# A change to a kernel

A Trainium2 kernel in Tile for eight cores. Each change is traced through the code before it is run; then its result is given, and at the end why.

## The inputs

From the reference program:

~~~python
D_MODEL = 1024
BATCH = 1
SEQ = 256
DEPTH = 2
N_META = 16
D_MIX = D_MODEL
POOL_WIDTH = D_MIX // 4
POOL_WINDOWS = (2, 4, 8, 16)
POOL_GROUP = POOL_WIDTH // len(POOL_WINDOWS)
CONV_WIDTH = D_MIX // 4
CONV_K = 3
GLA_WIDTH = D_MIX // 2
GLA_HEADS = 4
GLA_DV = GLA_WIDTH // GLA_HEADS
GLA_DK = GLA_DV // 2
GLA_KW = GLA_HEADS * GLA_DK
GLA_GATE_RANK = 16
GLA_TAU = 16.0
GLA_CHUNK = 64
D_FF = 2816
FFN_RESID = 0.5
EPS = 1e-6
PROJ_SIZES = (POOL_WIDTH, CONV_WIDTH, CONV_WIDTH, CONV_WIDTH, GLA_KW, GLA_KW, GLA_WIDTH, GLA_GATE_RANK, GLA_WIDTH)
D_PROJ = sum(PROJ_SIZES)
kernel_name = 'hymba_pool_conv_gla_macaron_block'
_drawn_inputs = setup_float32
def setup_float32(seed: int = 0) -> dict:
    key = jax.random.key(0)
    ks = jax.random.split(key, 22)
    f32 = jnp.float32
    nrm = lambda k, shape, s: jax.random.normal(k, shape, f32) * s
    gain = lambda k, shape: 1.0 + 0.02 * jax.random.normal(k, shape, f32)
    return {
        'x': nrm(ks[0], (BATCH, SEQ, D_MODEL), 1.0),
        'meta': nrm(ks[1], (N_META, D_MODEL), 1.0),
        'ffn1_pre': gain(ks[2], (DEPTH, D_MODEL)),
        'ffn1_post': gain(ks[3], (DEPTH, D_MODEL)),
        'ffn1_wg': nrm(ks[4], (DEPTH, D_MODEL, D_FF), D_MODEL ** -0.5),
        'ffn1_wu': nrm(ks[5], (DEPTH, D_MODEL, D_FF), D_MODEL ** -0.5),
        'ffn1_wd': nrm(ks[6], (DEPTH, D_FF, D_MODEL), D_FF ** -0.5),
        'mix_pre': gain(ks[7], (DEPTH, D_MODEL)),
        'mix_post': gain(ks[8], (DEPTH, D_MODEL)),
        'w_in': nrm(ks[9], (DEPTH, D_MODEL, D_PROJ), D_MODEL ** -0.5),
        'pool_w': nrm(ks[10], (DEPTH, len(POOL_WINDOWS), POOL_GROUP, POOL_GROUP), POOL_GROUP ** -0.5),
        'pool_scale': gain(ks[11], (DEPTH, POOL_WIDTH)),
        'conv_w': nrm(ks[12], (DEPTH, CONV_K, CONV_WIDTH), CONV_K ** -0.5),
        'gla_w2': nrm(ks[13], (DEPTH, GLA_GATE_RANK, GLA_KW), GLA_GATE_RANK ** -0.5),
        'gla_b2': nrm(ks[14], (DEPTH, GLA_KW), 0.01),
        'gla_norm': gain(ks[15], (DEPTH, GLA_WIDTH)),
        'w_out': nrm(ks[16], (DEPTH, D_MIX, D_MODEL), D_MIX ** -0.5),
        'ffn2_pre': gain(ks[17], (DEPTH, D_MODEL)),
        'ffn2_post': gain(ks[18], (DEPTH, D_MODEL)),
        'ffn2_wg': nrm(ks[19], (DEPTH, D_MODEL, D_FF), D_MODEL ** -0.5),
        'ffn2_wu': nrm(ks[20], (DEPTH, D_MODEL, D_FF), D_MODEL ** -0.5),
        'ffn2_wd': nrm(ks[21], (DEPTH, D_FF, D_MODEL), D_FF ** -0.5),
    }
def setup_float32(seed=0):
    import zlib
    import numpy as np
    out = dict(_drawn_inputs(seed))
    spreads = {}
    factors = {'ffn1_post': 3.232,
     'mix_post': 2.691,
     'pool_scale': 12.181,
     'gla_b2': 8.0,
     'gla_norm': 13.593,
     'ffn2_pre': 4.072,
     'ffn2_post': 16.417}
    for name, (base, spread) in spreads.items():
        noise = np.random.default_rng([zlib.crc32(name.encode()), seed]).standard_normal(out[name].shape)
        drawn = base * np.exp(spread * noise) if base else spread * noise
        out[name] = __import__('jax').numpy.asarray(drawn.astype(out[name].dtype))
    for name, factor in factors.items():
        out[name] = (out[name] * factor).astype(out[name].dtype)
    return out
def setup_inputs():
    return {k: jnp.asarray(v).astype(jnp.bfloat16) for k, v in setup_float32(0).items()}
~~~

## The kernel

This version passes the check below. Parts that the changes do not touch are left out, as marked.

~~~python
import bisect
import heapq
import numpy as np
import concourse.bass as bass
from concourse import mybir
BF = mybir.dt.bfloat16
F32 = mybir.dt.float32
AF = mybir.ActivationFunctionType
OP = mybir.AluOpType
GROUPS = [list(range(8))]
EPS = 1e-6
D = 1024
T = 17
NH = 8 * T
C = 68
HID = 352
MT = [(0, 128), (128, 128), (256, 96)]
def input_shard_spec():
    c8 = ("core_a", "core_b", "hbm")
    c4 = ("core_a", "core_b")
    return {
        "ffn1_wg": (None, None, c8), "ffn1_wu": (None, None, c8), "ffn1_wd": (None, c8, None),
        "ffn2_wg": (None, None, c8), "ffn2_wu": (None, None, c8), "ffn2_wd": (None, c8, None),
        "pool_w": (None, c4, "hbm", None), "pool_scale": (None, c4),
        "conv_w": (None, None, c8), "gla_w2": (None, None, c4), "gla_b2": (None, c4),
        "gla_norm": (None, c8),
    }
class Sched:
    def __init__(self):
        self.ops, self.lw, self.rd, self.avail = [], {}, {}, {}
    def op(self, eng, dur, fn, r=(), w=(), lat=0.13, early=0.0, fill=None):
        eng = eng if isinstance(eng, tuple) else (eng,)
        i = len(self.ops)
        deps, t0 = set(), 0.0
        for k in r:
            if k in self.lw:
                deps.add(self.lw[k])
            t0 = max(t0, self.avail.get(k, 0.0))
        for k in w:
            if k in self.lw:
                deps.add(self.lw[k])
            deps.update(self.rd.get(k, ()))
        deps.discard(i)
        for k in w:
            self.lw[k] = i
            self.rd[k] = []
        for k in r:
            self.rd.setdefault(k, []).append(i)
        self.nm = getattr(self, "nm", {})
        self.nm[i] = "_".join(str(x) for x in list(w)[0]) if w and isinstance(list(w)[0], tuple) else ""
        self.ops.append((eng, dur, fn, deps, lat, t0, early, fill))
# ... lines 52 to 59 left out
        start, on = [0.0] * n, [None] * n
# ... lines 61 to 86 left out
    def run(self, tries=24):
# ... lines 88 to 102 left out
        self.end, start, on = best
        print("model end", self.end)
        for i in sorted(range(n), key=lambda i: start[i]):
            if ops[i][1] == 0.8:
                print("SEND", start[i], self.nm[i])
        order = sorted((start[i] - ops[i][6], start[i], i) for i in range(n))
        pe_t = 0.9
        for _, st, i in order:
            o = ops[i]
            if on[i] == "pe":
                if o[7] is not None and st - pe_t > 0.12:
                    o[7](st - pe_t - 0.05)
                pe_t = st + o[1]
            o[2](on[i])
def kernel(tc, ins, outs):
    nc = tc.nc
    out = outs[0]
    pid_s = nc.sync.partition_id()
    pid_v = nc.vector.partition_id()
    V, S, G = nc.vector, nc.scalar, nc.gpsimd
    def bc(ap, n):
        return ap.unsqueeze(2).to_broadcast([ap.shape[0], ap.shape[1], n])
    sel_np = np.zeros((8, C, 2, 2 * T), np.float32)
# ... lines 126 to 138 left out
    with contextlib.ExitStack() as es:
        cst = es.enter_context(tc.sbuf_pool(name="cst", bufs=1))
        wts = es.enter_context(tc.sbuf_pool(name="wts", bufs=1))
        exb = es.enter_context(tc.sbuf_pool(name="exb", bufs=1))
        wk = es.enter_context(tc.sbuf_pool(name="wk", bufs=1))
        ps = es.enter_context(tc.psum_pool(name="ps", bufs=1))
        sd = Sched()
        A_, V_, P_, G_ = "act", "dve", "pe", "pool"
        last_pe = [None]
        gate_on = [False]
        class PEW:
            def __getattr__(self, n):
                f = getattr(nc.tensor, n)
                def g(*a, **k):
                    i = f(*a, **k)
                    last_pe[0] = i
                    return i
                return g
        PE = PEW()
        sync_dep = mybir.DependencyInfo(mybir.DependencyClass.Sync, mybir.DependencyReason.DATA)
        def load(key, dur, q, out_, in_, r=(), gated=True):
            def fn(e):
                with nc.allow_non_contiguous_dma(reason="weight slices"):
                    d = q.dma_start(out=out_, in_=in_)
                if gated and last_pe[0] is not None:
                    tc.add_manual_dep(d.ins, last_pe[0].ins.name, sync_dep, reason="pace the weight stream")
            sd.op(G_, dur, fn, r, [key], lat=2.0 if gated else 0.3, early=3.0 if gated else 2.0)
        xt = [cst.tile([C, D], BF, name=f"x{j}") for j in range(4)]
        gb = {}
        for n in ("ffn1_pre", "ffn1_post", "mix_pre", "mix_post", "ffn2_pre", "ffn2_post"):
            gb[n] = cst.tile([128, 2, 8], BF, name="gb_" + n)
        S.preload_act_table_set("natural_log_exp_and_others")
        nc.sync.dma_start(out=xt[0][16:C, :], in_=ins["x"][0, 0:C - 16, :])
        nc.sync.dma_start(out=xt[0][0:16, :], in_=ins["meta"][:, :])
        nc.sync.dma_start(out=xt[1][:], in_=ins["x"][0, C - 16:2 * C - 16, :])
        nc.gpsimd.dma_start(out=gb["ffn1_pre"][:], in_=ins["ffn1_pre"][:, :].rearrange("l (p k) -> p l k", k=8))
        W = {}
        def load_gu(f, l, n, gated=True):
            t = W[f, n, l] = wts.tile([128, 8, HID], BF, name=f"{f}{n}{l}")
            src = ins[f"{f}_{n}"][l, :, :].rearrange("(p k) n -> p k n", k=8)
            for hf in range(2):
                load((f, n, l, hf), 1.1, nc.sync, t[:, 4 * hf:4 * hf + 4], src[:, 4 * hf:4 * hf + 4], gated=gated)
        def load_wd(f, l, gated=True):
            t = W[f, "wd", l] = wts.tile([128, 3, D], BF, name=f"{f}wd{l}")
            for m, (o, n) in enumerate(MT):
                load((f, "wd", l, m), 0.75, nc.sync, t[0:n, m, :], ins[f"{f}_wd"][l, o:o + n, :], gated=gated)
        def load_ffn(f, l):
            load_gu(f, l, "wg")
            load_gu(f, l, "wu")
            load_wd(f, l)
        def load_mix(l):
            t = W["win", l] = wts.tile([128, 8, 512], BF, name=f"win{l}")
            gl = W["wgl", l] = wts.tile([128, 8, 16], BF, name=f"wgl{l}")
            w2 = W["w2", l] = wts.tile([16, 64], BF, name=f"w2{l}")
            sc = W["scb", l] = wts.tile([128, 8], BF, name=f"scb{l}")
            pw = W["pw", l] = wts.tile([32, 64], BF, name=f"pw{l}")
            wo = W["wo", l] = wts.tile([128, D], BF, name=f"wo{l}")
            wp = W["wp", l] = wts.tile([64, D], BF, name=f"wp{l}")
            src = ins["w_in"][l, :, :].rearrange("(p k) n -> p k n", k=8)
            hd = pid_s // 2
            par = pid_s % 2
            load(("wgl", l), 0.45, nc.sync, gl[:], src[:, :, 2048:2064])
            load(("w2", l), 0.1, nc.sync, w2[:], ins["gla_w2"][l, :, :])
            load(("scb", l, 0), 0.1, nc.sync, sc[64:128, 0:1], ins["gla_b2"][l, :].unsqueeze(1))
            load(("scb", l, 1), 0.1, nc.sync, sc[0:64, 1:2], ins["gla_norm"][l, :].unsqueeze(1))
            load(("scb", l, 1), 0.1, nc.sync, sc[0:64, 2:3], ins["pool_scale"][l, :].unsqueeze(1))
            load(("scb", l, 2), 0.1, nc.sync, sc[64:96, 3:6], ins["conv_w"][l, :, :].rearrange("k c -> c k"))
            load(("pw", l), 0.1, nc.sync, pw[:], ins["pool_w"][l, 0, :, :])
            load(("wp", l), 0.4, nc.sync, wp[:], ins["w_out"][l, bass.ds(hd * 64, 64), :])
            segs = [
                (2, 256, 64, 2064 + pid_s * 64),
                (0, 0, 64, 1024 + hd * 64), (0, 64, 64, 1280 + hd * 64),
                (1, 128, 64, 1536 + pid_s * 64), (1, 192, 64, 1536 + hd * 128 + 64 - par * 64),
                (3, 384, 32, 512 + pid_s * 32), (3, 416, 32, 768 + pid_s * 32),
                (3, 448, 32, 256 + pid_s * 32), (3, 480, 32, pid_s * 32),
            ]
            for (m, o, n, c) in segs:
                load(("win", l, m), 0.73 if n == 64 else 0.45, nc.sync, t[:, :, o:o + n], src[:, :, bass.ds(c, n)])
            load(("wo", l), 0.2, nc.sync, wo[0:64, :], ins["w_out"][l, bass.ds(512 + pid_s * 64, 64), :])
            load(("wo", l), 0.2, nc.sync, wo[64:96, :], ins["w_out"][l, bass.ds(256 + pid_s * 32, 32), :])
        load_gu("ffn1", 0, "wg", False)
        load_gu("ffn1", 0, "wu", False)
        load(("x", 2), 0.4, nc.sync, xt[2][:], ins["x"][0, 2 * C - 16:3 * C - 16, :], gated=False)
        load(("x", 3), 0.4, nc.sync, xt[3][:], ins["x"][0, 3 * C - 16:4 * C - 16, :], gated=False)
        load_wd("ffn1", 0, False)
        sel = cst.tile([C, 2, 2 * T], F32, name="sel")
        load("sel0", 0.2, nc.sync, sel[:], sel_d[bass.ds(pid_s, 1), :, :, :].rearrange("o a b c -> (o a) b c"), gated=False)
        for n in ("ffn1_post", "mix_pre", "mix_post", "ffn2_pre", "ffn2_post"):
            load(("gb", n), 0.1, nc.sync, gb[n][:], ins[n][:, :].rearrange("l (p k) -> p l k", k=8), gated=False)
        load_mix(0)
        load_ffn("ffn2", 0)
        invc = cst.tile([128, 2, NH], F32, name="invc")
        load("invc", 0.2, nc.sync, invc[96:128], inv_d[bass.ds(pid_s, 1), :, :, :].rearrange("o a b c -> (o a) b c"))
        load_ffn("ffn1", 1)
        load_mix(1)
        load_ffn("ffn2", 1)
        identf = cst.tile([128, 128], F32, name="identf")
        ident = cst.tile([128, 128], BF, name="ident")
        G.memset(identf[:], 1.0)
        G.affine_select(out=identf[:], in_=identf[:], compare_op=OP.is_equal, fill=0.0, base=0,
                        pattern=[[-1, 128]], channel_multiplier=1)
        V.tensor_copy(ident[:], identf[:])
        ones = cst.tile([128, 128], BF, name="ones")
        V.memset(ones[:], 1.0)
        onesf = cst.tile([128, NH], F32, name="onesf")
        V.memset(onesf[:], 1.0)
        mask = cst.tile([C, C], F32, name="mask")
        G.memset(mask[:], 1.0)
        G.affine_select(out=mask[:], in_=mask[:], compare_op=OP.is_ge, fill=0.0, base=0,
                        pattern=[[1, C]], channel_multiplier=-1)
        epst = cst.tile([128, 1], F32, name="epst")
        V.memset(epst[:], EPS)
        hlf = cst.tile([128, 1], F32, name="hlf")
        V.memset(hlf[:], float(np.log(0.5)))
        gain = gb
        wrm = cst.tile([128, 256], BF, name="wrm")
        V.memset(wrm[:], 1.0)
        selb = cst.tile([C, 2, 2 * T], BF, name="selb")
        n_sub = 6
        big = {h: exb.tile([128, 8 * D], BF, name=f"big{h}") for h in range(2)}
        fib = {h: big[h][0:T].rearrange("p (r d) -> p r d", d=D) for h in range(2)}
        def early(h, i):
            return big[h][:, 64 * T * i:64 * T * (i + 1)].rearrange("p (r f) -> p r f", f=8 * T)
        rsb, agb = {}, {}
        for s_ in range(n_sub):
            for h in range(2):
                rsb[s_, h] = early(h, 2 * s_) if s_ < 3 else exb.tile([128, 8, 8 * T], BF, name=f"rs{s_}{h}")[:]
                if s_ < n_sub - 1:
                    agb[s_, h] = early(h, 2 * s_ + 1) if s_ < 3 else exb.tile([128, 8, 8 * T], BF, name=f"ag{s_}{h}")[:]
        act0 = {h: exb.tile([128, 8, 8 * T], BF, name=f"a0{h}")[:] for h in range(2)}
        shared = [t[:] for t in big.values()] + [rsb[s_, h] for s_ in range(3, n_sub) for h in range(2)] + [agb[s_, h] for s_ in range(3, n_sub - 1) for h in range(2)]
        hres = {h: cst.tile([128, 8, T], F32, name=f"h{h}") for h in range(2)}
        gu = [ps.tile([128, 512], F32, name=f"gu{i}") for i in range(3)]
        dnb = [ps.tile([128, 512], F32, name=f"dn{i}") for i in range(3)]
        smb = ps.tile([128, 512], F32, name="smb")
        stb = ps.tile([128, 512], F32, name="stb")
        snd = {h: wk.tile([128, 8, 8, T], BF, name=f"snd{h}") for h in range(2)}
        hT = {h: wk.tile([128, 3, NH], BF, name=f"hT{h}") for h in range(2)}
        sg = {(h, m): wk.tile([128, NH], F32, name=f"sg{h}{m}") for h in range(2) for m in range(3)}
        sqt = {h: wk.tile([128, 8, T], BF, name=f"sq{h}") for h in range(2)}
        t1t = {h: wk.tile([128, 8, T], F32, name=f"t1{h}") for h in range(2)}
        hgt = {h: wk.tile([128, 8, T], F32, name=f"hg{h}") for h in range(2)}
        abt = {h: wk.tile([128, 8, T], BF, name=f"ab{h}") for h in range(2)}
        rt = {h: wk.tile([128, T], F32, name=f"r{h}") for h in range(2)}
        ant = [wk.tile([128, D], BF, name=f"an{i}") for i in range(2)]
        junk = wk.tile([C, D], BF, name="junk")
        junk2 = wk.tile([C, D], BF, name="junk2")
        woff = nc.vector.snap((pid_v * 0 + 2) << (pid_v // 2))
        def act(out_, in_, func, n, r, w, **kw):
            ps_src = any(k in ("sm", "st") or k[0] in ("gu", "Gt", "U", "dn") for k in r)
            sd.op(A_, (0.07 if ps_src else 0.115) + n * 0.0007 + (0.09 if "bias" in kw else 0.0),
                  lambda e: S.activation(out_, in_, func, **kw), r, w, lat=0.15)
        def dve(n, r, w, fn):
            sd.op(V_, 0.07 + n * 0.00104, lambda e: fn(), r, w, lat=0.13)
        def tt(out_, a, b, o, n, r, w):
            dve(n, r, w, lambda: V.tensor_tensor(out=out_, in0=a, in1=b, op=o))
        def cp(out_, in_, n, r, w, eng=(A_, V_)):
            sd.op(eng, 0.08 + n * 0.0009, lambda e: S.copy(out_, in_) if e == A_ else V.tensor_copy(out_, in_), r, w)
        def mm(cols, n, r, w, fn, fill=None):
            sd.op(P_, n * (0.002 + cols * 0.0005), lambda e: fn(), r, w, lat=0.2, fill=fill)
        def warm(ap):
            def f(gap):
                for _ in range(int(gap / 0.3)):
                    PE.matmul(ap, ones[:], wrm[:], start=True, stop=True)
            return f
        def rstd(out_, src, n, cnt, r, w, np_=128, half=False):
            act(out_, src, AF.Ln, n, r, w, scale=1.0 / cnt, bias=epst[:np_, 0:1])
            act(out_, out_, AF.Exp, n, w, w, scale=-0.5, **(dict(bias=hlf[:np_, 0:1]) if half else {}))
        with tc.collective(replica_groups=GROUPS, shared_outs=shared, sems=24) as cc:
            sem_i = [0]
            def next_sem():
                s_ = cc.sems[sem_i[0]]
                sem_i[0] += 1
                return s_
            def send(dst, src, r, w, **kw):
                sem = next_sem()
                def fn(e):
                    inc = cc.remote_dma_broadcast_einops(dst, src, remote_sem=sem, **kw)
                    cc.wait_inc(sem, inc, acquire=[dst])
                sd.op(G_, 0.8, fn, r, w, lat=0.7)
            def first_norm(h):
                for j in (2 * h, 2 * h + 1):
                    ss = wk.tile([C, 1], F32, name=f"ss0{j}")
                    an = ant[j % 2][0:C]
                    if j % 2 == 0:
                        act(junk[:], xt[j][:], AF.Square, D + 200, [("x", j)], ["junk", ("ss", j)], accum_out=ss[:])
                    else:
                        dve(D, [("x", j)], ["junk2", ("ss", j)], lambda j=j, ss=ss: V.tensor_tensor_reduce(
                            out=junk2[:], in0=xt[j][:], in1=xt[j][:], scale=1.0, scalar=0.0, op0=OP.mult, op1=OP.add, accum_out=ss[:]))
                    rstd(ss[:], ss[:], 1, D, [("ss", j)], [("ss", j)], C)
                    dve(D // 2, [("ss", j), ("x", j)], [("an", j % 2)], lambda an=an, j=j, ss=ss: V.tensor_scalar(
                        out=an, in0=xt[j][:], scalar1=ss[:, 0:1], scalar2=None, op0=OP.mult))
                    pt = gu[j % 2][:].bitcast(BF)[:, 0:8 * C].rearrange("p (k t) -> p k t", k=8)
                    anv = an.rearrange("t (p k) -> t k p", k=8)
                    def tr(pt=pt, anv=anv):
                        for k in range(8):
                            PE.transpose(pt[:, k, :], anv[:, k, :], ident[:C, :C])
                    mm(128, 8, [("an", j % 2), "ident"], [("gu", j % 2)], tr, warm(gu[j % 2][:, 0:256]))
                    dst = act0[h].rearrange("p r (k t) -> p k r t", t=T)
                    tt(act0[h][:, 4 * (j % 2):4 * (j % 2) + 4].rearrange("p r (k t) -> p r k t", t=T),
                       pt.rearrange("p k (r t) -> p r k t", t=T),
                       gain["ffn1_pre"][:, 0, :].unsqueeze(1).unsqueeze(3).to_broadcast([128, 4, 8, T]),
                       OP.mult, 8 * C, [("gu", j % 2)], [("a0", h, j % 2)])
            def first_res(h):
                ph = smb[:, 0:8 * T].rearrange("p (k t) -> p k t", t=T)
                def f():
                    for k in range(8):
                        for jj in range(2):
                            xv = xt[2 * h + jj][:].rearrange("t (p k) -> t k p", k=8)
                            PE.matmul(ph[:, k, :], xv[:, k, :], selb[:, jj, 0:T], start=(jj == 0), stop=(jj == 1))
                mm(64, 16, [("x", 2 * h), ("x", 2 * h + 1), "sel"], ["sm"], f)
                cp(hres[h][:], ph, 8 * T, ["sm"], [("h", h)], V_)
            def scatter(s, h, banks):
                for i, (b, ks) in enumerate(banks):
                    pd = dnb[b][:, 0:3 * NH].rearrange("p (k n) -> p k n", n=NH)
                    o = snd[h][:, :, ks[0]:ks[-1] + 1, :].rearrange("p r k t -> p k r t")
                    i_ = pd[:, 0:len(ks), :].rearrange("p k (r t) -> p k r t", t=T)
                    cp(o, i_, len(ks) * NH, [("dn", b)], [("snd", h, b)])
                send(rsb[s, h], snd[h][:].rearrange("p r k t -> p r (k t)"), [("snd", h, b) for b in range(3)],
                     [("rs", s, h)], rearrange="R p S f -> S p R f")
            KS = ((0, 1, 2), (3, 4, 5), (6, 7))
            def finish(s, h, post, l, pre, lp):
                pff = smb[:, 0:8 * T]
                pf = pff.rearrange("p (k t) -> p k t", t=T)
                sq, t1, hg, ab, r = sqt[h], t1t[h], hgt[h], abt[h], rt[h]
                n = 8 * T
                def f():
                    for q in range(8):
                        PE.matmul(pff, ident[:], rsb[s, h][:, q], start=(q == 0), stop=(q == 7))
                mm(NH, 8, [("rs", s, h), "ident"], ["sm"], f, warm(smb[:, 0:256]))
                act(sq[:], pf, AF.Square, n, ["sm"], [("sq", h)])
                tt(t1[:], pf, bc(gain[post][:, l, :], T), OP.mult, n, ["sm", ("gb", post)], [("t1", h)])
                def stats():
                    for k in range(8):
                        PE.matmul(stb[:, 0:T], ones[:], sq[:, k, :], start=(k == 0), stop=(k == 7))
                mm(40, 8, [("sq", h)], ["st"], stats, warm(stb[:, 0:256]))
                rstd(r[:], stb[:, 0:T], T, D, ["st"], [("r", h)], half=post != "mix_post")
                rb = r[:].unsqueeze(1).to_broadcast([128, 8, T])
                tt(t1[:], t1[:], rb, OP.mult, n, [("t1", h), ("r", h)], [("t1", h)])
                if pre is None:
                    tt(ab[:], t1[:], hres[h][:], OP.add, n, [("t1", h), ("h", h)], [("ab", h)])
                    pt = smb[:].bitcast(BF)[0:T, 0:D].rearrange("t (k p) -> t k p", k=8)
                    def tr():
                        for k in range(8):
                            PE.transpose(pt[:, k, :], ab[:, k, :], ident[:])
                    mm(64, 8, [("ab", h)], ["sm"], tr)
                    fin = ant[h][0:T]
                    cp(fin.rearrange("t (p k) -> t k p", k=8), pt, D, ["sm"], [("fin", h)])
                    send(fib[h], fin, [("fin", h)], [("fib", h)], repeat="R p f -> S p R f")
                    def wr(e):
                        if h == 0:
                            nc.sync.dma_start(out=out[0, 0:1, :], in_=fib[0][16:17, 0, :])
                            nc.sync.dma_start(out=out[0, 1:120, :].rearrange("(r i) d -> i r d", i=T), in_=fib[0][:, 1:8, :])
                        else:
                            nc.sync.dma_start(out=out[0, 120:256, :].rearrange("(r i) d -> i r d", i=T), in_=fib[1])
                    sd.op("sp", 0.1, wr, [("fib", h)], [])
                    return
                tt(hres[h][:], t1[:], hres[h][:], OP.add, n, [("t1", h)], [("h", h)])
                act(sq[:], hres[h][:], AF.Square, n, [("h", h)], [("sq", h)])
                tt(hg[:], hres[h][:], bc(gain[pre][:, lp, :], T), OP.mult, n, [("h", h), ("gb", pre)], [("hg", h)])
                mm(40, 8, [("sq", h)], ["st"], stats, warm(stb[:, 0:256]))
                rstd(r[:], stb[:, 0:T], T, D, ["st"], [("r", h)])
                tt(ab[:], hg[:], rb, OP.mult, n, [("hg", h), ("r", h)], [("ab", h)])
                send(agb[s, h], ab[:].rearrange("p k t -> p (k t)"), [("ab", h)], [("ag", s, h)],
                     repeat="R p f -> S p R f")
            def rhs_of(src):
                v = src.rearrange("p r (k t) -> p k r t", t=T)
                return lambda k: v[:, k]
            def split(ap):
                return ap.rearrange("p (r t) -> p r t", t=T)
            gi = [0]
            def next_gu():
                gi[0] += 1
                return gi[0] % 3
            def ffn(s, h, src, keys, f, l, first=False):
                rhs = rhs_of(src)
                bs = [next_gu() for _ in MT]
                pg = [gu[b][:, 0:2 * NH].rearrange("p (i n) -> p i n", i=2) for b in bs]
                def g_or_u(m, i, w):
                    o, n = MT[m]
                    def f_():
                        for k in range(8):
                            PE.matmul(split(pg[m][:n, i, :]), W[f, w, l][:, k, o:o + n], rhs(k), start=(k == 0), stop=(k == 7))
                    mm(NH, 8, keys + [(f, w, l, 0), (f, w, l, 1)], [("gu", bs[m])] + ([("U", bs[m])] if i else [("Gt", bs[m])]), f_, None if i else warm(gu[bs[m]][:, 0:256]))
                def silu(m):
                    o, n = MT[m]
                    b = bs[m]
                    e_ = sg[h, m][:n]
                    ek = ("sg", h, m)
                    act(e_, pg[m][:n, 0, :], AF.Exp, NH, [("Gt", b)], [ek], scale=-1.0)
                    dve(NH // 2, [ek], [ek], lambda: V.tensor_scalar(out=e_, in0=e_, scalar1=1e18, scalar2=None, op0=OP.min))
                    act(e_, e_, AF.Ln, NH, [ek], [ek], bias=onesf[:n, 0:1])
                    act(e_, e_, AF.Exp, NH, [ek], [ek], scale=-1.0)
                    tt(e_, e_, pg[m][:n, 0, :], OP.mult, NH, [ek, ("Gt", b)], [ek])
                    tt(hT[h][:n, m, :], e_, pg[m][:n, 1, :], OP.mult, NH, [ek, ("U", b), ("gu", b)], [("hT", h, m)])
                if first:
                    for i, w in enumerate(("wg", "wu")):
                        for m in range(3):
                            g_or_u(m, i, w)
                    for m in range(3):
                        silu(m)
                else:
                    for m in range(3):
                        for i, w in enumerate(("wg", "wu")):
                            g_or_u(m, i, w)
                        silu(m)
                wdv = W[f, "wd", l][:].rearrange("q m (p k) -> q m k p", k=8)
                for m, (_, n) in enumerate(MT):
                    for b, ks in enumerate(KS):
                        def f_(m=m, n=n, b=b, ks=ks):
                            for i, k in enumerate(ks):
                                PE.matmul(dnb[b][:, i * NH:i * NH + NH], wdv[:n, m, k, :], hT[h][:n, m, :],
                                          start=(m == 0 and i == 0), stop=(m == 2 and i == len(ks) - 1))
                        mm(NH, len(ks), [("hT", h, m), (f, "wd", l, m)], [("dn", b)], f_, None if m else warm(dnb[b][:, 0:256]))
                scatter(s, h, list(enumerate(KS)))
            def prep_mix(l):
                sc = cst.tile([128, 8], F32, name=f"sc{l}")
                W["sc", l] = sc
                dve(2, [("scb", l, 0)], [("sc", l)], lambda: V.tensor_copy(sc[64:128, 0:1], W["scb", l][64:128, 0:1]))
                dve(2, [("scb", l, 1)], [("sc1", l)], lambda: V.tensor_copy(sc[0:64, 1:3], W["scb", l][0:64, 1:3]))
                dve(2, [("scb", l, 2)], [("sc2", l)], lambda: V.tensor_copy(sc[64:96, 3:6], W["scb", l][64:96, 3:6]))
                gT = dnb[0][:].bitcast(BF)[0:16, 0:1024].rearrange("q (k p) -> q k p", k=8)
                def f1():
                    for k in range(8):
                        PE.transpose(gT[:, k, :], W["wgl", l][:, k, :], ident[:])
                mm(64, 8, [("wgl", l), "ident"], [("dn", 0)], f1)
                gTs = ant[0][0:16].rearrange("q (k p) -> q k p", k=8)
                cp(gTs, gT, 1024, [("dn", 0)], [("an", 0)])
                pl = dnb[1][:].rearrange("p (k n) -> p k n", k=8)
                def f2():
                    for k in range(8):
                        PE.matmul(pl[:, k, :], gTs[:, k, :], W["w2", l][:], start=True, stop=True)
                mm(64, 8, [("an", 0), ("w2", l)], [("dn", 1)], f2)
                cp(W["win", l][:, :, 320:384], pl, 512, [("dn", 1)], [("wing", l)])
                pT = dnb[2][:].bitcast(BF)[0:64, 0:32]
                mm(64, 1, [("pw", l)], [("dn", 2)], lambda: PE.transpose(pT, W["pw", l][:], ident[:32, :32]))
                pTs = ant[1][0:64, 0:32]
                dve(32, [("dn", 2), ("sc1", l)], [("an", 1)],
                    lambda: V.tensor_scalar(out=pTs, in0=pT, scalar1=sc[0:64, 2:3], scalar2=None, op0=OP.mult))
                for hf in range(2):
                    pp = dnb[hf][0:32, :]
                    mm(512, 1, [("an", 1), ("wp", l)], [("dn", hf)], lambda pp=pp, hf=hf: PE.matmul(
                        pp, pTs, W["wp", l][:, 512 * hf:512 * hf + 512], start=True, stop=True))
                    cp(W["wo", l][96:128, 512 * hf:512 * hf + 512], pp, 512, [("dn", hf)], [("wop", l, hf)])
            mst = {}
            def mix_state(l):
                if l:
                    mst[l] = mst[0]
                    return
                mst[l] = dict(
                    b=cst.tile([128, 2 * NH], F32, name=f"b{l}"),
                    kT=cst.tile([128, 2 * NH], BF, name=f"kT{l}"),
                    vt=cst.tile([C, 4, 128], BF, name=f"vt{l}"),
                    z=cst.tile([128, 2 + 2 * NH], F32, name=f"z{l}"),
                    cs=cst.tile([128, 16 + 2 * NH], F32, name=f"cs{l}"),
                )
                V.memset(mst[l]["z"][64:96, 0:2], 0.0)
                V.memset(mst[l]["cs"][96:128, 0:16], 0.0)
            mxt = {}
            def mtile(h, name, shape, dt):
                if (h, name) not in mxt:
                    mxt[h, name] = wk.tile(shape, dt, name=f"m_{name}{h}")
                return mxt[h, name]
            def mixer(s, h, src, keys, l):
                rhs = rhs_of(src)
                st_ = mst[l]
                win, sc = W["win", l], W["sc", l]
                t0 = h * NH
                def proj(m, extra=[]):
                    b = next_gu()
                    p = gu[b][:, 0:NH]
                    def f():
                        for k in range(8):
                            PE.matmul(split(p), win[:, k, 128 * m:128 * m + 128], rhs(k), start=(k == 0), stop=(k == 7))
                    mm(NH, 8, keys + [("win", l, m)] + extra, [("gu", b)], f, warm(gu[b][:, 0:256]))
                    return p, ("gu", b)
                def K(n):
                    return ("m", h, n)
                mT = mtile(h, "mT", [128, NH], BF)
                pc, pck = proj(2, [("wing", l)])
                ab = mtile(h, "ab", [128, NH], F32)
# ... lines 520 to 563 left out
                def fv():
                    for c in range(2):
                        PE.transpose(pvt[:, c, :], vT[:, C * c:C * c + C], ident[:])
# ... lines 567 to 577 left out
                    def f(c=c, ci=ci, psc=psc):
                        for j in range(ci + 1):
                            PE.matmul(psc[:, j, :], kts[c][:, C * j:C * j + C], qs[:, C * c:C * c + C], start=True, stop=True)
# ... lines 581 to 585 left out
                    def f(c=c, ci=ci, sct=sct):
                        for j in range(ci + 1):
                            PE.matmul(po[:, C * c:C * c + C], st_["vt"][:, j, :], sct[:, j, :], start=(j == 0), stop=(j == ci))
# ... lines 589 to 598 left out
                tt(mT[64:96], cv[64:96], pd[64:96], OP.mult, NH, [K("cv"), pdk], [K("mT1")])
                csk = [("cs", l, 0)] if h else []
                dve(2 * NH, [pdk] + csk, [("cs", l, h)], lambda: V.tensor_tensor_scan(
                    out=cs[96:128, 16 + t0:16 + t0 + NH], data0=onesf[96:128, 0:NH], data1=pd[96:128],
                    initial=(0.0 if h == 0 else cs[96:128, 15 + t0:16 + t0]), op0=OP.mult, op1=OP.add))
                tt(cv[96:128], cs[96:128, 16 + t0:16 + t0 + NH], cs[96:128, bass.ds(16 + t0 - woff, NH)], OP.subtract,
                   NH, csk + [("cs", l, h)], [K("pl")])
                tt(cv[96:128], cv[96:128], invc[96:128, h, :], OP.mult, NH, [K("pl"), "invc"], [K("pl")])
                tt(mT[96:128], cv[96:128], pd[96:128], OP.subtract, NH, [K("pl"), pdk], [K("mT2")])
                osq = mtile(h, "osq", [128, NH], BF)
                pok = [K("po0"), K("po1"), ("dn", 2)]
                act(osq[:], po, AF.Square, NH, pok, [K("osq")])
                tt(eg[:], eg[:], po[0:64], OP.mult, NH, pok + [K("eg")], [K("eg")])
                pst = stb[0:64, 0:NH]
                mm(NH, 1, [K("osq")], ["st"], lambda: PE.matmul(pst, ones[:, 0:64], osq[:], start=True, stop=True))
                lr = mtile(h, "lr", [64, NH], F32)
                rstd(lr[:], pst, NH, 128, ["st"], [K("lr")], 64)
                tt(mT[0:64], eg[:], lr[:], OP.mult, NH, [K("eg"), K("lr")], [K("mT0")])
                wov = W["wo", l][:].rearrange("q (p k) -> q k p", k=8)
                for b_, ks in enumerate(KS):
                    def f(b_=b_, ks=ks):
                        for i, k in enumerate(ks):
                            PE.matmul(dnb[b_][:, i * NH:i * NH + NH], wov[:, k, :], mT[:], start=True, stop=True)
                    mm(NH, len(ks), [K("mT0"), K("mT1"), K("mT2"), ("wop", l, 0), ("wop", l, 1), ("wo", l)], [("dn", b_)], f, warm(dnb[b_][:, 0:256]))
                scatter(s, h, list(enumerate(KS)))
            sd.avail[("x", 0)] = 2.7
            sd.avail[("x", 1)] = 3.3
            for l in range(2):
                mix_state(l)
            first_norm(0)
            dve(10, ["sel0"], ["sel"], lambda: V.tensor_copy(selb[:], sel[:]))
            first_norm(1)
            def src_of(s, h):
                if s == 0:
                    return act0[h], [("a0", h, q) for q in range(2)]
                return agb[s - 1, h], [("ag", s - 1, h)]
            for l in range(2):
                s = 3 * l
                for h in range(2):
                    a_, ks_ = src_of(s, h)
                    ffn(s, h, a_, ks_, "ffn1", l, first=(s == 0 and h == 0))
                    if s == 0:
                        first_res(h)
                    finish(s, h, "ffn1_post", l, "mix_pre", l)
                    if h == 0 and l == 0:
                        prep_mix(0)
                for h in range(2):
                    a_, ks_ = src_of(s + 1, h)
                    mixer(s + 1, h, a_, ks_, l)
                    finish(s + 1, h, "mix_post", l, "ffn2_pre", l)
                for h in range(2):
                    a_, ks_ = src_of(s + 2, h)
                    ffn(s + 2, h, a_, ks_, "ffn2", l)
                    if l == 0:
                        finish(s + 2, h, "ffn2_post", l, "ffn1_pre", 1)
                        if h == 0:
                            prep_mix(1)
                    else:
                        finish(s + 2, h, "ffn2_post", l, None, None)
            E_ = mybir.EngineType
            with tc.manual_schedule(engines={E_.PE, E_.Activation, E_.DVE, E_.Pool, E_.SP}):
                sd.run()
~~~

## The check

Each version is built for the chip and then run in the instruction-level simulator with its race detector on. The run must end, and the outputs must be finite and agree with the reference within bounds. A version can fail by a data race, a semaphore race, a deadlock, NaN or inf, wrong values, a read of memory that it has not written, or a refusal by the build. The simulator fills memory that was never written with NaN and refuses most reads of bytes that still belong to an earlier tile. Tile gives a tile its slot at its first write; tiles of one tag take their slots in the order in which the code first writes them, while other ready work may be reordered; a deadlock over slots is found when the kernel is built.

## Change 1, to the kernel above

~~~diff
--- before.py
+++ after.py
@@ -111,7 +111,7 @@
             o = ops[i]
             if on[i] == "pe":
                 if o[7] is not None and st - pe_t > 0.12:
-                    o[7](st - pe_t - 0.05)
+                    o[7]((st - pe_t - 0.05) * (2.6 if st < 9 else 1))
                 pe_t = st + o[1]
             o[2](on[i])
 def kernel(tc, ins, outs):
@@ -162,7 +162,7 @@
                     d = q.dma_start(out=out_, in_=in_)
                 if gated and last_pe[0] is not None:
                     tc.add_manual_dep(d.ins, last_pe[0].ins.name, sync_dep, reason="pace the weight stream")
-            sd.op(G_, dur, fn, r, [key], lat=2.0 if gated else 0.3, early=3.0 if gated else 2.0)
+            sd.op(G_, dur, fn, r, [key] + ([("ffn1", key[1], 0, key[3])] if key[0] == "ffn2" and key[2] == 1 else []), lat=2.0 if gated else 0.3, early=3.0 if gated else 2.0)
         xt = [cst.tile([C, D], BF, name=f"x{j}") for j in range(4)]
         gb = {}
         for n in ("ffn1_pre", "ffn1_post", "mix_pre", "mix_post", "ffn2_pre", "ffn2_post"):
@@ -174,12 +174,12 @@
         nc.gpsimd.dma_start(out=gb["ffn1_pre"][:], in_=ins["ffn1_pre"][:, :].rearrange("l (p k) -> p l k", k=8))
         W = {}
         def load_gu(f, l, n, gated=True):
-            t = W[f, n, l] = wts.tile([128, 8, HID], BF, name=f"{f}{n}{l}")
+            t = W[f, n, l] = W["ffn1", n, 0] if (f, l) == ("ffn2", 1) else wts.tile([128, 8, HID], BF, name=f"{f}{n}{l}")
             src = ins[f"{f}_{n}"][l, :, :].rearrange("(p k) n -> p k n", k=8)
             for hf in range(2):
                 load((f, n, l, hf), 1.1, nc.sync, t[:, 4 * hf:4 * hf + 4], src[:, 4 * hf:4 * hf + 4], gated=gated)
         def load_wd(f, l, gated=True):
-            t = W[f, "wd", l] = wts.tile([128, 3, D], BF, name=f"{f}wd{l}")
+            t = W[f, "wd", l] = W["ffn1", "wd", 0] if (f, l) == ("ffn2", 1) else wts.tile([128, 3, D], BF, name=f"{f}wd{l}")
             for m, (o, n) in enumerate(MT):
                 load((f, "wd", l, m), 0.75, nc.sync, t[0:n, m, :], ins[f"{f}_wd"][l, o:o + n, :], gated=gated)
         def load_ffn(f, l):
@@ -231,7 +231,6 @@
         load("invc", 0.2, nc.sync, invc[96:128], inv_d[bass.ds(pid_s, 1), :, :, :].rearrange("o a b c -> (o a) b c"))
         load_ffn("ffn1", 1)
         load_mix(1)
-        load_ffn("ffn2", 1)
         identf = cst.tile([128, 128], F32, name="identf")
         ident = cst.tile([128, 128], BF, name="ident")
         G.memset(identf[:], 1.0)
@@ -267,6 +266,8 @@
                     agb[s_, h] = early(h, 2 * s_ + 1) if s_ < 3 else exb.tile([128, 8, 8 * T], BF, name=f"ag{s_}{h}")[:]
         act0 = {h: exb.tile([128, 8, 8 * T], BF, name=f"a0{h}")[:] for h in range(2)}
         shared = [t[:] for t in big.values()] + [rsb[s_, h] for s_ in range(3, n_sub) for h in range(2)] + [agb[s_, h] for s_ in range(3, n_sub - 1) for h in range(2)]
+        rgb = {(s_, h): exb.tile([128, 8, T], F32, name=f"rg{s_}{h}") for s_ in (1, 2, 4) for h in range(2)}
+        shared += [t[:] for t in rgb.values()]
         hres = {h: cst.tile([128, 8, T], F32, name=f"h{h}") for h in range(2)}
         gu = [ps.tile([128, 512], F32, name=f"gu{i}") for i in range(3)]
         dnb = [ps.tile([128, 512], F32, name=f"dn{i}") for i in range(3)]
@@ -280,7 +281,16 @@
         hgt = {h: wk.tile([128, 8, T], F32, name=f"hg{h}") for h in range(2)}
         abt = {h: wk.tile([128, 8, T], BF, name=f"ab{h}") for h in range(2)}
         rt = {h: wk.tile([128, T], F32, name=f"r{h}") for h in range(2)}
-        ant = [wk.tile([128, D], BF, name=f"an{i}") for i in range(2)]
+        ant = [wk.tile([64, D], BF, name=f"an{i}") for i in range(2)]
+        ust = {(h, m): wk.tile([128, NH], F32, name=f"us{h}{m}") for h in range(2) for m in range(3)}
+        gst = {(h, m): wk.tile([128, NH], F32, name=f"gs{h}{m}") for h in range(2) for m in range(3)}
+        t1g = {h: wk.tile([128, 8, T], F32, name=f"t1g{h}") for h in range(2)}
+        hgp = {h: wk.tile([128, 8, T], F32, name=f"hgp{h}") for h in range(2)}
+        R0 = {h: wk.tile([128, NH], F32, name=f"R0{h}") for h in range(2)}
+        dgt = [wk.tile([C, C], F32, name=f"dg{j}") for j in range(2)]
+        GG = {s_: cst.tile([128, 8], F32, name=f"GG{s_}") for s_ in (1, 2, 4)}
+        PREP = {0: ("ffn1_post", 0, "mix_pre", 0), 1: ("mix_post", 0, "ffn2_pre", 0), 2: ("ffn2_post", 0, "ffn1_pre", 1),
+                3: ("ffn1_post", 1, "mix_pre", 1), 4: ("mix_post", 1, "ffn2_pre", 1)}
         junk = wk.tile([C, D], BF, name="junk")
         junk2 = wk.tile([C, D], BF, name="junk2")
         woff = nc.vector.snap((pid_v * 0 + 2) << (pid_v // 2))
@@ -304,37 +314,33 @@
         def rstd(out_, src, n, cnt, r, w, np_=128, half=False):
             act(out_, src, AF.Ln, n, r, w, scale=1.0 / cnt, bias=epst[:np_, 0:1])
             act(out_, out_, AF.Exp, n, w, w, scale=-0.5, **(dict(bias=hlf[:np_, 0:1]) if half else {}))
-        with tc.collective(replica_groups=GROUPS, shared_outs=shared, sems=24) as cc:
+        with tc.collective(replica_groups=GROUPS, shared_outs=shared, sems=30) as cc:
             sem_i = [0]
             def next_sem():
                 s_ = cc.sems[sem_i[0]]
                 sem_i[0] += 1
                 return s_
-            def send(dst, src, r, w, **kw):
+            def send(dst, src, r, w, dur=0.8, **kw):
                 sem = next_sem()
                 def fn(e):
                     inc = cc.remote_dma_broadcast_einops(dst, src, remote_sem=sem, **kw)
                     cc.wait_inc(sem, inc, acquire=[dst])
-                sd.op(G_, 0.8, fn, r, w, lat=0.7)
+                sd.op(G_, dur, fn, r, w, lat=0.7)
             def first_norm(h):
                 for j in (2 * h, 2 * h + 1):
                     ss = wk.tile([C, 1], F32, name=f"ss0{j}")
-                    an = ant[j % 2][0:C]
-                    if j % 2 == 0:
-                        act(junk[:], xt[j][:], AF.Square, D + 200, [("x", j)], ["junk", ("ss", j)], accum_out=ss[:])
-                    else:
-                        dve(D, [("x", j)], ["junk2", ("ss", j)], lambda j=j, ss=ss: V.tensor_tensor_reduce(
-                            out=junk2[:], in0=xt[j][:], in1=xt[j][:], scale=1.0, scalar=0.0, op0=OP.mult, op1=OP.add, accum_out=ss[:]))
                     rstd(ss[:], ss[:], 1, D, [("ss", j)], [("ss", j)], C)
-                    dve(D // 2, [("ss", j), ("x", j)], [("an", j % 2)], lambda an=an, j=j, ss=ss: V.tensor_scalar(
-                        out=an, in0=xt[j][:], scalar1=ss[:, 0:1], scalar2=None, op0=OP.mult))
+                    dg = dgt[j % 2]
+                    dve(40, [("ss", j), "ident"], [("dg", j % 2)], lambda ss=ss, dg=dg: V.tensor_scalar(
+                        out=dg[:], in0=identf[0:C, 0:C], scalar1=ss[:, 0:1], scalar2=None, op0=OP.mult))
+                    mm(300, 1, [("dg", j % 2)], ["st"], lambda dg=dg: PE.matmul(stb[:, 0:C], onesf[0:C, 0:128], dg[:], start=True, stop=True))
+                    cp(R0[h][:, C * (j % 2):C * (j % 2) + C], stb[:, 0:C], C, ["st"], [("R", 0, h, j % 2)])
                     pt = gu[j % 2][:].bitcast(BF)[:, 0:8 * C].rearrange("p (k t) -> p k t", k=8)
-                    anv = an.rearrange("t (p k) -> t k p", k=8)
-                    def tr(pt=pt, anv=anv):
+                    xv = xt[j][:].rearrange("t (p k) -> t k p", k=8)
+                    def tr(pt=pt, xv=xv):
                         for k in range(8):
-                            PE.transpose(pt[:, k, :], anv[:, k, :], ident[:C, :C])
-                    mm(128, 8, [("an", j % 2), "ident"], [("gu", j % 2)], tr, warm(gu[j % 2][:, 0:256]))
-                    dst = act0[h].rearrange("p r (k t) -> p k r t", t=T)
+                            PE.transpose(pt[:, k, :], xv[:, k, :], ident[:C, :C])
+                    mm(128, 8, [("x", j), "ident"], [("gu", j % 2)], tr, warm(gu[j % 2][:, 0:256]))
                     tt(act0[h][:, 4 * (j % 2):4 * (j % 2) + 4].rearrange("p r (k t) -> p r k t", t=T),
                        pt.rearrange("p k (r t) -> p r k t", t=T),
                        gain["ffn1_pre"][:, 0, :].unsqueeze(1).unsqueeze(3).to_broadcast([128, 4, 8, T]),
@@ -367,6 +373,9 @@
                         PE.matmul(pff, ident[:], rsb[s, h][:, q], start=(q == 0), stop=(q == 7))
                 mm(NH, 8, [("rs", s, h), "ident"], ["sm"], f, warm(smb[:, 0:256]))
                 act(sq[:], pf, AF.Square, n, ["sm"], [("sq", h)])
+                defer = s in GG
+                if defer:
+                    tt(t1g[h][:], pf, bc(GG[s][:], T), OP.mult, n, ["sm", ("GG", s)], [("t1g", h)])
                 tt(t1[:], pf, bc(gain[post][:, l, :], T), OP.mult, n, ["sm", ("gb", post)], [("t1", h)])
                 def stats():
                     for k in range(8):
@@ -374,6 +383,11 @@
                 mm(40, 8, [("sq", h)], ["st"], stats, warm(stb[:, 0:256]))
                 rstd(r[:], stb[:, 0:T], T, D, ["st"], [("r", h)], half=post != "mix_post")
                 rb = r[:].unsqueeze(1).to_broadcast([128, 8, T])
+                if defer:
+                    tt(t1g[h][:], t1g[h][:], rb, OP.mult, n, [("t1g", h), ("r", h)], [("t1g", h)])
+                    tt(ab[:], t1g[h][:], hgp[h][:], OP.add, n, [("t1g", h), ("hgp", h)], [("ab", h)])
+                    send(agb[s, h], ab[:].rearrange("p k t -> p (k t)"), [("ab", h)], [("ag", s, h)],
+                         repeat="R p f -> S p R f")
                 tt(t1[:], t1[:], rb, OP.mult, n, [("t1", h), ("r", h)], [("t1", h)])
                 if pre is None:
                     tt(ab[:], t1[:], hres[h][:], OP.add, n, [("t1", h), ("h", h)], [("ab", h)])
@@ -395,12 +409,22 @@
                     return
                 tt(hres[h][:], t1[:], hres[h][:], OP.add, n, [("t1", h)], [("h", h)])
                 act(sq[:], hres[h][:], AF.Square, n, [("h", h)], [("sq", h)])
-                tt(hg[:], hres[h][:], bc(gain[pre][:, lp, :], T), OP.mult, n, [("h", h), ("gb", pre)], [("hg", h)])
-                mm(40, 8, [("sq", h)], ["st"], stats, warm(stb[:, 0:256]))
-                rstd(r[:], stb[:, 0:T], T, D, ["st"], [("r", h)])
-                tt(ab[:], hg[:], rb, OP.mult, n, [("hg", h), ("r", h)], [("ab", h)])
-                send(agb[s, h], ab[:].rearrange("p k t -> p (k t)"), [("ab", h)], [("ag", s, h)],
-                     repeat="R p f -> S p R f")
+                if defer:
+                    mm(40, 8, [("sq", h)], ["st"], stats)
+                    rr = wk.tile([128, T], F32, name=f"rr{s}{h}")
+                    rstd(rr[:], stb[:, 0:T], T, D, ["st"], [("rr", s, h)])
+                    send(rgb[s, h][:], rr[:], [("rr", s, h)], [("R", s + 1, h, 0), ("R", s + 1, h, 1)], dur=0.3,
+                         repeat="R p f -> S p R f")
+                else:
+                    tt(hg[:], hres[h][:], bc(gain[pre][:, lp, :], T), OP.mult, n, [("h", h), ("gb", pre)], [("hg", h)])
+                    mm(40, 8, [("sq", h)], ["st"], stats, warm(stb[:, 0:256]))
+                    rstd(r[:], stb[:, 0:T], T, D, ["st"], [("r", h)])
+                    tt(ab[:], hg[:], rb, OP.mult, n, [("hg", h), ("r", h)], [("ab", h)])
+                    send(agb[s, h], ab[:].rearrange("p k t -> p (k t)"), [("ab", h)], [("ag", s, h)],
+                         repeat="R p f -> S p R f")
+                if s + 1 in GG:
+                    _, _, pre2, lp2 = PREP[s + 1]
+                    tt(hgp[h][:], hres[h][:], bc(gain[pre2][:, lp2, :], T), OP.mult, n, [("h", h), ("gb", pre2)], [("hgp", h)])
             def rhs_of(src):
                 v = src.rearrange("p r (k t) -> p k r t", t=T)
                 return lambda k: v[:, k]
@@ -420,17 +444,24 @@
                         for k in range(8):
                             PE.matmul(split(pg[m][:n, i, :]), W[f, w, l][:, k, o:o + n], rhs(k), start=(k == 0), stop=(k == 7))
                     mm(NH, 8, keys + [(f, w, l, 0), (f, w, l, 1)], [("gu", bs[m])] + ([("U", bs[m])] if i else [("Gt", bs[m])]), f_, None if i else warm(gu[bs[m]][:, 0:256]))
+                Rv = (R0[h] if s == 0 else rgb[s - 1, h])[:]
+                if s:
+                    Rv = Rv.rearrange("p r t -> p (r t)")
+                Rk = [("R", s, h, 0), ("R", s, h, 1)]
                 def silu(m):
                     o, n = MT[m]
                     b = bs[m]
-                    e_ = sg[h, m][:n]
-                    ek = ("sg", h, m)
-                    act(e_, pg[m][:n, 0, :], AF.Exp, NH, [("Gt", b)], [ek], scale=-1.0)
+                    e_, u_ = sg[h, m][:n], ust[h, m][:n]
+                    g_ = gst[h, m][:n]
+                    ek, uk, gk = ("sg", h, m), ("us", h, m), ("gs", h, m)
+                    tt(g_, pg[m][:n, 0, :], Rv[:n], OP.mult, NH, [("Gt", b)] + Rk, [gk])
+                    act(e_, g_, AF.Exp, NH, [gk], [ek], scale=-1.0)
                     dve(NH // 2, [ek], [ek], lambda: V.tensor_scalar(out=e_, in0=e_, scalar1=1e18, scalar2=None, op0=OP.min))
                     act(e_, e_, AF.Ln, NH, [ek], [ek], bias=onesf[:n, 0:1])
                     act(e_, e_, AF.Exp, NH, [ek], [ek], scale=-1.0)
-                    tt(e_, e_, pg[m][:n, 0, :], OP.mult, NH, [ek, ("Gt", b)], [ek])
-                    tt(hT[h][:n, m, :], e_, pg[m][:n, 1, :], OP.mult, NH, [ek, ("U", b), ("gu", b)], [("hT", h, m)])
+                    tt(u_, pg[m][:n, 1, :], Rv[:n], OP.mult, NH, [("U", b), ("gu", b)] + Rk, [uk])
+                    tt(u_, u_, g_, OP.mult, NH, [uk, gk], [uk])
+                    tt(hT[h][:n, m, :], e_, u_, OP.mult, NH, [ek, uk], [("hT", h, m)])
                 if first:
                     for i, w in enumerate(("wg", "wu")):
                         for m in range(3):
@@ -623,8 +654,13 @@
                 scatter(s, h, list(enumerate(KS)))
             sd.avail[("x", 0)] = 2.7
             sd.avail[("x", 1)] = 3.3
+            sd.avail["late"] = 6.0
             for l in range(2):
                 mix_state(l)
+            for s_ in GG:
+                po_, lo_, pr_, lr_ = PREP[s_]
+                dve(8, [("gb", po_), ("gb", pr_)], [("GG", s_)], lambda s_=s_, po_=po_, lo_=lo_, pr_=pr_, lr_=lr_: V.tensor_tensor(
+                    out=GG[s_][:], in0=gain[po_][:, lo_, :], in1=gain[pr_][:, lr_, :], op=OP.mult))
             first_norm(0)
             dve(10, ["sel0"], ["sel"], lambda: V.tensor_copy(selb[:], sel[:]))
             first_norm(1)
@@ -642,6 +678,8 @@
                     finish(s, h, "ffn1_post", l, "mix_pre", l)
                     if h == 0 and l == 0:
                         prep_mix(0)
+                if l == 0:
+                    load_ffn("ffn2", 1)
                 for h in range(2):
                     a_, ks_ = src_of(s + 1, h)
                     mixer(s + 1, h, a_, ks_, l)
~~~

### Trace

1. The diff in order.
- `run`: warm-up gap scaled by 2.6 when `st < 9`.
- `load`: an extra write key `("ffn1", key[1], 0, key[3])` for `ffn2` layer 1.
- `load_gu`, `load_wd`: `ffn2` layer 1 reuses the `ffn1` layer 0 tiles.
- `load_ffn("ffn2", 1)` moves to after the `ffn1` pair of layer 0.
- New shared `rgb` tiles for s = 1, 2, 4.
- `ant` goes from 128 to 64 partitions; new `ust`, `gst`, `t1g`, `hgp`, `R0`, `dgt`, `GG`, `PREP`.
- Semaphores 24 to 30; `send` takes `dur`.
- `first_norm`: the `an` scaling and both sum-of-squares instructions go; a diagonal matmul through `stb` fills `R0`, and transposes read `xt`.
- `finish`: a deferred path sends an unnormalised `ab`, then the rstd as `rgb`.
- `ffn`: `silu` multiplies gate and up by `Rv`.
- `GG` products are issued before `first_norm(0)`.

2. The warm-up change repeats `PE.matmul(ap, ones[:], wrm[:], start=True, stop=True)` more often. Each call sits directly before the group that writes the same bank, on the same engine. For `warm(gu[...])` the following group starts with `start=(k == 0)`. The Trainium skill page on PSUM says that a first matmul clears the written bits of its bank and quadrants and overwrites, so surplus warm-up results are replaced. More repeats change time only.

3. Weight reuse: does every shape agree? `W["ffn1", "wg", 0]` is `[128, 8, HID]` and `W["ffn1", "wd", 0]` is `[128, 3, D]`, the shapes `ffn2` needs. The key for `("ffn2","wg",1,0)` becomes also `("ffn1","wg",0,0)`; for `wd`, `key[3]` is m. Since `load_ffn("ffn2", 1)` is now registered after both `ffn` calls of s = 0, `deps.update(self.rd.get(k, ()))` picks up their matmuls.

4. One doubt remains there: `order` sorts by `start[i] - ops[i][6]`, and `early` is 3.0, so could the load be emitted before the last reader? Its modelled start is after the reader ends, but emission is 3.0 earlier. The placement lines are left out, so the start cannot be formed. Many loads precede it on the `pool` queue (`mix` 0, `ffn2` 0, `ffn1` 1, `mix` 1), which pushes it late. It stays a possibility, not a finding.

5. Semaphores: scatters give 6 × 2 = 12, `agb` sends 5 × 2 = 10, the final sends 2, total 24. The deferred sends add 3 × 2 = 6, giving 30, which matches `sems=30`. No entry is reused.

6. `ant` at 64 partitions: `gTs` uses 0:16, `pTs` 0:64, `fin` 0:17. `first_norm` no longer takes 0:68. All remaining slices fit.

7. Space: the reuse drops two `[128, 8, 352]` bf16 tiles and one `[128, 3, 1024]` tile, 2 × 5632 + 6144 = 17408 bytes per partition. New: `rgb` 6 × 544 = 3264, `ust` and `gst` 12 × 544 = 6528, `t1g` and `hgp` 2176, `R0` 1088, `dgt` 544, and `GG`, `rr` about 500. That is about 14.1 KB, less than what is freed.

8. `first_norm` by hand, j = 0. `ss = wk.tile([C, 1], F32, name="ss00")` makes a fresh tile. Formerly `act(junk[:], xt[0][:], AF.Square, ..., accum_out=ss[:])` wrote it; for j = 1 `V.tensor_tensor_reduce(..., accum_out=ss[:])` did. Both lines are deleted and nothing stands in their place. The next line is `rstd(ss[:], ss[:], 1, D, [("ss", j)], [("ss", j)], C)`.

9. Who writes `ss` before that? `rstd` begins with `act(out_, src, AF.Ln, ...)`, where `src` and `out_` are both `ss[:]`, so its first access is a read of 68 × 1 fp32 never written. Could some other line do it? `ss` is local to the loop, its name is unique per j, and the key `("ss", j)` has no other writer. The left-out lines cannot reach this local tile. `sd.avail["late"]` is set but no printed line uses it, and `junk`, `junk2` are now without writers. The same holds for j = 1, 2, 3, on every schedule.

10. What follows from it: NaN or refused bytes enter `Ln`, then `Exp`, then `dg`, then the matmul into `stb`, `R0`, and every `silu` of s = 0 through `Rv`. The downstream path spreads it; the origin is the unwritten read.

11. The new diagonal matmul otherwise: `onesf[0:C, 0:128]` is `[68, 128]` fp32, `dg` is `[68, 68]` fp32, the output is `stb[:, 0:68]`, within one bank. The copy reads it under key `"st"`. The two halves of `R0` are columns 0:68 and 68:136, and `Rk` names both keys. `identf` is written before.

12. `finish` deferred: for s = 1, `hgp` is written in the call for s = 0, since `s + 1 in GG`; for s = 2 in s = 1; for s = 4 in s = 3. `ab` equals `pre` times the new residual, as `GG` is post times pre. The rstd follows in `rgb[s, h]`, read in `ffn` for s = 2, 3, 5 as `rgb[s - 1, h]`. Each read has a sender, and the key `("R", s + 1, h, 0)` orders it. `mixer` never receives an unnormalised input, since s = 0 and s = 3 take the `else` branch.

13. Scaling in `silu`: gate and up both get `Rv[:n]`, `[n, 136]`; the product order gives sigmoid(g)·g·u. In `tt(g_, pg..., Rv)` only one input is PSUM, as the Trainium skill asks of VectorE.

14. Weighing: the early emission of step 4 is only possible. The unwritten `ss` of step 9 is certain and sits in the first compute of the kernel. The forecast is that the run stops on a read of memory that was never written, at the `Ln` over `ss`; should that read be let through, NaN would be the next symptom.

Verdict before the run: it reads memory that it has not written, or goes out of bounds (chance of passing: 2 in 100).

### Result

The version read memory that it had not written, or went out of bounds.

~~~text
concourse.bass_interp.WorkerFailure: Worker process crashed during simulation: 1 (exit code 1), 2 (exit code 1), 3 (exit code 1), 5 (exit code 1), 6 (exit code 1), 7 (exit code 1)
Worker 1 raised RuntimeError: Attempt to read data for sbuf tensor ss00_259 (id: 122) accessed memory that's uninitialized
(The other workers' errors are in this exception's `raised`, and on stderr.)
~~~

## Trying a fix

Step 9 found it: worker 1's `ss00_259` is `ss` for j = 0, read by `Ln` in `rstd` after the change deleted its writers. The repair must supply both `accum_out=ss[:]` sums of squares, since j = 1, 2, 3 lack theirs too.

~~~diff
--- before.py
+++ after.py
@@ -330,4 +330,9 @@
                 for j in (2 * h, 2 * h + 1):
                     ss = wk.tile([C, 1], F32, name=f"ss0{j}")
+                    if j % 2 == 0:
+                        act(junk[:], xt[j][:], AF.Square, D + 200, [("x", j)], ["junk", ("ss", j)], accum_out=ss[:])
+                    else:
+                        dve(D, [("x", j)], ["junk2", ("ss", j)], lambda j=j, ss=ss: V.tensor_tensor_reduce(
+                            out=junk2[:], in0=xt[j][:], in1=xt[j][:], scale=1.0, scalar=0.0, op0=OP.mult, op1=OP.add, accum_out=ss[:]))
                     rstd(ss[:], ss[:], 1, D, [("ss", j)], [("ss", j)], C)
                     dg = dgt[j % 2]
~~~

Both branches write all 68 rows of `ss`, and the key `("ss", j)` places them before `rstd` for all four j. The tiles and scratch already exist, so space and the 30 semaphores stay the same. The hidden risk is step 4: a reused weight tile loaded 3.0 early, ahead of its last reader. About 36 units of modelled loads likely push it late enough, so a pass is expected. Chance of passing: 83 in 100.

The patched version passed the check.

The run confirms that giving `ss` its writers back cures the fault; the patched version was not run on a chip. It gives up only the deletion of the two sums of squares. The diagonal matmul, the transposes from `xt` and the deferred sends stay. That the 36 units of loads come before the reused tiles' loads was a guess at left-out placement lines; the pass shows no damage, not that order.

## Why change 1 failed

The deciding rule, that the bytes which an activation such as this `Ln` reads must be written before it reads them, is the check's. Before the change the two instructions with `accum_out` wrote `("ss", j)` ahead of the same `rstd` call. By the code a chip would be harmed as well: no instruction computes the sum, so the gate and up values in every `silu` of s = 0 would be scaled by a factor that `Ln` and `Exp` form from whatever bytes lay in SBUF (not run).

The trace in hindsight. Steps 8 and 9 decided it, with the right tile, the right reader and the right deleted writers.

False: step 14, "sits in the first compute of the kernel". The memsets and the `ident` copy are called directly, before `sd.run()` emits anything. Step 1 is loose as well where it says that the `GG` products "are issued before `first_norm(0)`": they are only registered earlier with `sd.op`, and `run` emits the ops by their modelled start less `early`. Step 2 is false where it says that after `warm(gu[...])` "the following group starts with `start=(k == 0)`": in `first_norm` the transposes `PE.transpose(pt[:, k, :], xv[:, k, :], ident[:C, :C])` follow it. They overwrite what they write as well, so its conclusion about the warm-up results stands.

The recounts hold: 12 + 10 + 2 + 6 = 30 semaphores, 17408 bytes freed and 14104 added.

Step 4 rested on the left-out placement lines. The patched version keeps the shared weight tiles and `early=3.0`, so in the simulator that doubt did no damage; a chip is not run. Step 14 forecast a refused read and kept NaN as the fallback; the message shows the refusal.

To carry over. When a change removes a scaling step and folds its statistic in elsewhere, check for each tile still read, here `ss`, that the instruction filling it through `accum_out` was not deleted along with that step.
